# Transformer block with adaptive norms, two SwiGLU FFNs and retention-softmax mixing

A Trainium2 kernel in Tile, and a series of changes to it. Each change is traced through the code, then its result is given.

The kernel streams weight blocks from HBM through four `raws` buffers, splits each (all but `first_raw`) into an F32R high and low part on ACT and DVE, and sums three matmuls per block into PSUM banks. Eight banks are shared by the pools `psa` (four), `psm` (two) and `psd` (two). The first FFN's early chunks are computed in four groups of D-blocks while the conditioning vectors are reduced row by row on DVE, and partial sums are parked in SBUF by `to_parts` between groups. Generators such as `coming` and `pace["steps"]` are advanced at set points between visits or matmul pieces, so that conditioning work is interleaved with the products. Tracked data dependencies and slot releases order the engines; in `manual_schedule` blocks, PE, DVE and ACT also keep the order of the code.

## The inputs

The reference program's inputs, by name, type and shape:

~~~text
x: float32 [1, 256, 2048]
c: float32 [1, 2048]
w_ada: float32 [1, 2048, 18432]
b_ada: float32 [1, 18432]
norm_ffn1: float32 [1, 2048]
w_ffn1_gu: float32 [1, 2048, 11264]
w_ffn1_down: float32 [1, 5632, 2048]
norm_mix: float32 [1, 2048]
w_in: float32 [1, 2048, 13312]
w_ret_branch: float32 [1, 2048, 2048]
w_swa_branch: float32 [1, 2048, 2048]
w_out: float32 [1, 2048, 2048]
sinks: float32 [1, 32]
norm_ffn2: float32 [1, 2048]
w_ffn2_gu: float32 [1, 2048, 11264]
w_ffn2_down: float32 [1, 5632, 2048]
norm_final: float32 [2048]
~~~

## The kernel

This version passes the check below. Parts that the changes do not touch are left out, as marked.

~~~python
from contextlib import ExitStack
import numpy as np
import concourse.bass as bass
import concourse.tile as tile
from concourse import mybir
from concourse._compat import with_exitstack
F32 = mybir.dt.float32
F32R = mybir.dt.float32r
U16 = mybir.dt.uint16
AF = mybir.ActivationFunctionType
ALU = mybir.AluOpType
AX = mybir.AxisListType
PSUM = bass.MemoryType.PSUM
P = 128
S = 256
D = 2048
DFF = 5632
NT = S // P
KD = D // P
KF = DFF // P
CH = 512
KB = 4
EPS = 1e-6
RAWS = 4
EARLY = 8
RH, RDK, RDV = 8, 128, 256
QH, KVH, HD = 32, 8, 64
O_RQ, O_RK, O_RV, O_RG = 0, 1024, 2048, 4096
O_SQ, O_SK, O_SV, O_GR, O_GS = 6144, 8192, 8704, 9216, 11264
C_ID = 0
C_COS = C_ID + P
C_SIN = C_COS + NT * 64
C_MASK = C_SIN + NT * 64
C_DEC = C_MASK + 3 * P
C_END = C_DEC + RH * 2 * P
# ... lines 36 to 89 left out
):
# ... lines 91 to 93 left out
    one = ctx.enter_context(tc.tile_pool(name="one", bufs=1))
    raws = ctx.enter_context(tc.tile_pool(name="raws", bufs=RAWS))
    wsp = ctx.enter_context(tc.tile_pool(name="wsp", bufs=3))
    asp = ctx.enter_context(tc.tile_pool(name="asp", bufs=2))
    slots = ctx.enter_context(tc.tile_pool(name="slots", bufs=4))
    tmp = ctx.enter_context(tc.tile_pool(name="tmp", bufs=5))
    flat = ctx.enter_context(tc.tile_pool(name="flat", bufs=3))
    back = ctx.enter_context(tc.tile_pool(name="back", bufs=4))
    two = ctx.enter_context(tc.tile_pool(name="two", bufs=2))
    psa = ctx.enter_context(tc.tile_pool(name="psa", bufs=4, space=PSUM))
    psm = ctx.enter_context(tc.tile_pool(name="psm", bufs=2, space=PSUM))
    psd = ctx.enter_context(tc.tile_pool(name="psd", bufs=2, space=PSUM))
    HALF = -0.5
    uid = [0]
    def nm(s):
        uid[0] += 1
        return f"{s}_{uid[0]}"
    def acc_bank():
        return psa.tile([P, CH], F32, tag="acc", name=nm("pa"))
    def bank():
        return psm.tile([P, CH], F32, tag="ps", name=nm("ps"))
    def side_bank():
        return psd.tile([P, CH], F32, tag="pd", name=nm("pd"))
    def t512():
        return tmp.tile([P, CH], F32, tag="t512", name=nm("t"))
    def a512():
        return t512()
    def slot():
        return slots.tile([P, KD * S], F32, tag="slot", name=nm("slot"))
    def small(n, tag):
        return two.tile([P, n], F32, tag=tag, name=nm(tag))
    small_c = one.tile([P, C_DEC], F32, tag="small_c", name="small_c")
    ident = small_c[:, C_ID : C_ID + P]
    c_row = one.tile([P, D], F32, tag="row", name="c_row")[0:1, :]
    nc.sync.dma_start(c_row, c)
    b_rows = b_ada.rearrange("(k p) -> k p", p=P)
    rows = t512()
    def small_loads():
        nc.scalar.dma_start(ident, consts[:, C_ID : C_ID + P])
        nc.scalar.dma_start(rows[:, P : 2 * P], b_rows[:P])
        nc.scalar.dma_start(rows[:KD, :P], norm_ffn1[0].rearrange("(k p) -> k p", p=P))
        for i, src in enumerate((norm_mix, norm_ffn2)):
            nc.gpsimd.dma_start(
                rows[i * KD : (i + 1) * KD, 3 * P :], src[0].rearrange("(k p) -> k p", p=P)
            )
        nc.gpsimd.dma_start(rows[: 9 * KD - P, 2 * P : 3 * P], b_rows[P:])
    x_sb = one.tile([P, NT, D], F32, tag="x", name="x_sb")
    eps = one.tile([P, 1], F32, tag="eps", name="eps")
# ... lines 142 to 144 left out
    sink_b = one.tile([P, QH], F32, tag="sink", name="sink_b")
    cact = one.tile([P, D], F32, tag="cact", name="cact")
    def spread(j):
        pt = acc_bank()
        nc.tensor.matmul(pt, ones, c_row[:, j * CH : (j + 1) * CH], start=True, stop=True)
        nc.scalar.activation(cact[:, j * CH : (j + 1) * CH], pt, AF.Silu)
    gains = one.tile([P, 3, KD], F32, tag="gains", name="gains")
    bcols = one.tile([P, 9, KD], F32, tag="bcols", name="bcols")
    all_b = bcols.rearrange("p m k -> p (m k)")
    def columns_first():
        pt = bank()
        nc.tensor.transpose(pt[:, :KD], rows[:KD, :P], ident[:KD, :KD])
        nc.tensor.transpose(pt[:, P : 2 * P], rows[:, P : 2 * P], ident)
        nc.scalar.mul(gains[:, 0, :], pt[:, :KD], HALF)
        nc.scalar.copy(all_b[:, :P], pt[:, P : 2 * P])
    def columns_rest():
        pt = bank()
        n, at = 2 * KD, 9 * KD - P
        with tc.issue_after(newest[-1]):
            nc.tensor.transpose(pt[:, :n], rows[:n, 3 * P :], ident[:n, :n])
            nc.tensor.transpose(
                pt[:, P : P + at], rows[:at, 2 * P : 3 * P], ident[:at, :at]
            )
        nc.vector.tensor_copy(gains[:, 1:, :].rearrange("p g k -> p (g k)"), pt[:, :n])
        nc.vector.tensor_copy(all_b[:, P:], pt[:, P : P + at])
        for m in (4, 7):
            nc.vector.tensor_scalar_add(bcols[:, m, :], bcols[:, m, :], 1.0)
    modc = one.tile([P, 9, KD], F32, tag="modc", name="modc")
    AQ = 4
    def ada_load(m, k, w, loads=1):
        src = w_ada[(m * KD + k) * P : (m * KD + k + 1) * P, :]
        for i in range(loads):
            at = slice(i * D // loads, (i + 1) * D // loads)
            nc.sync.dma_start(w[:, at], src[:, at])
    def ada_pass(k, w, sums, q, passes=AQ):
        at = slice(q * D // passes, (q + 1) * D // passes)
        nc.vector.tensor_tensor_reduce(
            out=w[:, at],
            in0=w[:, at],
            in1=cact[:, at],
            scale=1.0,
            scalar=0.0,
            op0=ALU.mult,
            op1=ALU.add,
            accum_out=sums[:, k, q : q + 1],
        )
    def ada_sums():
        return two.tile([P, KD, AQ], F32, tag="sums", name=nm("sums"))
    def ada_end(m, ks, sums, i=None, passes=AQ):
        dest = modc[:, m, ks]
        if passes > 1:
            nc.vector.tensor_reduce(
                out=dest, in_=sums[:, ks, :passes], axis=AX.X, op=ALU.add
            )
            nc.vector.tensor_add(dest, dest, bcols[:, m, ks])
        else:
            nc.vector.tensor_add(dest, sums[:, ks, 0], bcols[:, m, ks])
        if i is not None:
            nc.vector.tensor_mul(dest, dest, gains[:, i, ks])
    def raw_row():
        raw = raws.tile([P, KB, CH], F32, tag="raw", name=nm("raw"))
        return raw.rearrange("p k n -> p (k n)")
    def two_rows(both=None):
        both = slot() if both is None else both
        turn = [both[:, :D], both[:, D:]]
        def place():
            turn.append(turn.pop(0))
            return turn[-1]
        return place
    def conditioning(outputs, place, behind):
        tiles = [(m, k) for m, _, _ in outputs for k in range(KD)]
        held = {}
        step = 0
        for m, gain, row in outputs:
            sums = ada_sums()
            for k in range(KD):
                for q in range(AQ):
                    for i in range(step // AQ, min((step + pace["ahead"]) // AQ + 1, len(tiles))):
                        if i not in held:
                            held[i] = place()
                            ada_load(*tiles[i], held[i])
                    if behind is not None and step < 2 * AQ:
                        with tc.issue_after(behind.ins):
                            ada_pass(k, held[step // AQ], sums, q)
                    else:
                        ada_pass(k, held[step // AQ], sums, q)
                    step += 1
                    if k == KD - 1 and q == AQ - 1:
                        ada_end(m, slice(0, KD), sums, gain)
                        if row is not None:
                            gate_out(m, row)
                    yield
    def gate_out(m, row):
        ps = bank()
        nc.tensor.transpose(ps[:KD, :P], modc[:, m, :], ident)
        flat = t512()[:KD, :P]
        nc.scalar.mul(flat, ps[:KD, :P], row)
        nc.gpsimd.dma_start(gate_d[m // 3].rearrange("(k p) -> k p", p=P), flat)
    def gate_row():
        return one.tile([P, D], F32, tag="row", name=nm("row"))
    gate_d = [tc.dram_tile([D], F32, name=f"gate_d{i}") for i in range(3)]
    def gate_load(row, m):
        return nc.gpsimd.dma_start(row, gate_d[m // 3][None, :].broadcast_to([P, D]))
    pace = {"steps": iter(()), "rate": 0.0, "due": 0.0, "behind": None}
    def set_pace(outputs, halves, place, ahead):
        assert next(pace["steps"], None) is None
        pace["steps"] = conditioning(outputs, place, pace["behind"])
        pace["rate"] = len(outputs) * KD * AQ / halves
        pace["due"] = 0.0
        pace["ahead"] = ahead
    def tick():
        pace["due"] += pace["rate"]
        while pace["due"] >= 1.0:
            pace["due"] -= 1.0
            next(pace["steps"], None)
    turns = []
    def turn_step():
        for one_turn in list(turns):
            if next(one_turn, turns) is turns:
                turns.remove(one_turn)
    def soon(one_turn):
        next(one_turn)
        turns.append(one_turn)
    side = []
    def step():
        while side:
            try:
                next(side[0])
                break
            except StopIteration:
                side.pop(0)
    def load(w, kb, c0):
        raw = raws.tile([P, KB, CH], F32, tag="raw", name=nm("raw"))
        nc.sync.dma_start(raw, w[c0 // CH, :, kb * KB : (kb + 1) * KB, :])
        return raw
    def products(banks, ah, al, wh, wl, starts, ends, halves=range(NT)):
        n = ah.shape[1]
        for j in range(n):
            first, last = starts and j == 0, ends and j == n - 1
            for t in halves:
                ts = slice(t * P, (t + 1) * P)
                ps = banks[t]
                nc.tensor.matmul(ps, ah[:, j, ts], wh[:, j, :], start=first, stop=False)
                nc.tensor.matmul(ps, al[:, j, ts], wh[:, j, :], start=False, stop=False)
                newest.append(
                    nc.tensor.matmul(
                        ps, ah[:, j, ts], wl[:, j, :], start=False, stop=last
                    ).ins
                )
                del newest[:-1]
    def split(pool, tag, src, n, hi_engine="act"):
        k = src.shape[1]
        hi = pool.tile([P, 2, n], F32R, tag=tag + "h", name=nm(tag + "h"))[:, :k, :]
        lo = pool.tile([P, 2, n], F32R, tag=tag + "l", name=nm(tag + "l"))[:, :k, :]
        cast.append(nc.scalar.copy(hi, src).ins)
        del cast[:-1]
        low.append(nc.vector.tensor_sub(lo, src, hi.bitcast(F32)).ins)
        del low[:-1]
        return hi, lo
    cast, low, newest = [], [], []
    def pair_tile():
        return asp.tile([P, 2, CH], F32, tag="a", name=nm("a"))
    class Held:
        def __init__(self):
            self.hi = one.tile([P, KD, S], F32R, tag="hh", name=nm("hh"))
            self.lo = one.tile([P, KD, S], F32R, tag="hl", name=nm("hl"))
        def pair(self, k2):
            return self.hi[:, 2 * k2 : 2 * k2 + 2, :], self.lo[:, 2 * k2 : 2 * k2 + 2, :]
    class Whole:
        def __init__(self, tiles):
            self.tiles = tiles
        def pair(self, k2, home=None):
# ... lines 317 to 325 left out
            return hi, lo
    def gemm_part(act, w, col0s, banks, kb, KT, ahead=None):
        pairs = [act.pair(kb * 2 + h) for h in range(2)]
        for i, c0 in enumerate(col0s):
            raw = None if ahead else load(w, kb, c0)
            for h in range(2):
                if ahead:
                    wh, wl = ahead[h]
                else:
                    wh, wl = split(wsp, "w", raw[:, 2 * h : 2 * h + 2, :], CH)
                ah, al = pairs[h]
                products(
                    banks[i], ah, al, wh, wl, kb + h == 0, kb * KB + 2 * h + 2 == KT
                )
                tick()
            turn_step()
    def gemm(act, w, col0s, KT=KD, ahead=None):
        banks = [[acc_bank() for _ in range(NT)] for _ in col0s]
        for kb in range(KT // KB):
            gemm_part(act, w, col0s, banks, kb, KT, None if kb else ahead)
            step()
        return banks
    def home_tile():
        return slots.tile([P, 2, KD * P], F32R, tag="slot", name=nm("home"))
    def views_of(home):
        return [home[:, i].rearrange("p (k n) -> p k n", n=CH) for i in range(2)]
    def home_views():
        return views_of(home_tile())
    def at_first_use(make):
        made = []
        def get():
            if not made:
                made.append(make())
            return made[0]
        return get
    def weight(w, kb, c0, home=None):
        raw = load(w, kb, c0)
        def part(h):
            src = raw[:, 2 * h : 2 * h + 2, :]
            if home is None:
                return split(wsp, "w", src, CH)
            hi, lo = (home[i][:, 2 * h : 2 * h + 2, :] for i in range(2))
            nc.scalar.copy(hi, src)
            nc.vector.tensor_sub(lo, src, hi.bitcast(F32))
            return hi, lo
        return part
    def weight_by_parts(w, kb, c0, home=None):
        raw = load(w, kb, c0)
        made = {}
        def high(h):
            if home is None:
                made[h] = [
                    wsp.tile([P, 2, CH], F32R, tag=tag, name=nm(tag)) for tag in ("wh", "wl")
                ]
            else:
                views = home()
                made[h] = [view[:, 2 * h : 2 * h + 2, :] for view in views]
            nc.scalar.copy(made[h][0], raw[:, 2 * h : 2 * h + 2, :])
        def low(h):
            hi, lo = made[h]
            pace["behind"] = nc.vector.tensor_sub(
                lo, raw[:, 2 * h : 2 * h + 2, :], hi.bitcast(F32)
            )
        return high, low, made
    def transpose_to(dest, src_of, n, ps=None):
        ps = ps or bank()
        for j in range(n):
            nc.tensor.transpose(ps[:, j * P : (j + 1) * P], src_of(j), ident)
        nc.any.tensor_copy(dest, ps[:, : n * P])
    def words(t):
        return t.bitcast(U16).rearrange("p (n i) -> p n i", i=2)
    def turn_by_dma(dest, src, pool=flat, tag="flat"):
        held = {}
        def apart():
            planes = pool.tile([P, CH], F32, tag=tag, name=nm("flat"))
            planes = planes.bitcast(U16).rearrange("p (i n) -> p i n", i=2)
            with tc.issue_after(cast[-1]):
                for i in range(2):
                    nc.scalar.copy(planes[:, i, :], words(src)[:, :, i])
            held["planes"] = planes
        def turn():
            turned = back.tile([P, 2, KB, P], U16, tag="back", name=nm("back"))
            nc.sync.dma_start_transpose(
                turned.rearrange("p i k n -> p (i k) n"),
                held["planes"].rearrange("p i n -> p (i n)"),
            )
            held["turned"] = turned
        into = dest.bitcast(U16).rearrange("p k (s i) -> p k s i", i=2)
        def together():
            with tc.issue_after(cast[-1]):
                for i in range(2):
                    nc.scalar.copy(into[:, :, :, i], held["turned"][:, i])
# ... lines 418 to 430 left out
    def flat_tile():
        return flat.tile([P, CH], F32, tag="flat", name=nm("flat"))
    def square_sum(dest, src, unread=side_bank):
        nc.scalar.activation(unread(), src, AF.Square, accum_out=dest)
    def root_table():
        nc.scalar.activation(small(1, "root"), eps, AF.Abs_reciprocal_sqrt)
    def mean_of_three(ssq, t):
        b = small(1, "base")
        nc.vector.tensor_reduce(
            out=b, in_=ssq[:, t * 4 : t * 4 + 3], axis=AX.X, op=ALU.add
        )
        nc.vector.tensor_scalar(
            out=b, in0=b, scalar1=1.0 / D, scalar2=EPS, op0=ALU.mult, op1=ALU.add
        )
        return b
    class Root:
        def __init__(self, ssq, t):
            self.base = mean_of_three(ssq, t)
            self.last = ssq[:, t * 4 + 3 : t * 4 + 4]
            self.r, self.v, self.q = (small(1, tag) for tag in ("rs1", "var", "rq1"))
        def root(self):
            nc.scalar.activation(
                self.r, self.last, AF.Abs_reciprocal_sqrt, bias=self.base, scale=1.0 / D
            )
        def mean(self):
            nc.vector.tensor_scalar(
                out=self.v, in0=self.last, scalar1=1.0 / D, scalar2=self.base,
                op0=ALU.mult, op1=ALU.add,
            )
        def near(self):
            nc.vector.scalar_tensor_tensor(
                out=self.q, in0=self.v, scalar=self.r, in1=self.r, op0=ALU.mult, op1=ALU.mult
            )
        def nearer(self):
            nc.vector.scalar_tensor_tensor(
                out=self.r, in0=self.q, scalar=-3.0, in1=self.r, op0=ALU.add, op1=ALU.mult
            )
        def all(self):
            for piece in (self.root, self.mean, self.near, self.nearer):
                piece()
            return self.r
    def modulated(h, k, src, m_shift):
        nc.scalar.activation(
            h, src, AF.Identity,
            bias=modc[:, m_shift, k : k + 1], scale=modc[:, m_shift + 1, k : k + 1],
        )
    def parts_of_h(held, k, h):
        h = h.rearrange("p (k s) -> p k s", s=S)
        nc.scalar.copy(held.hi[:, k : k + 2, :], h)
        nc.vector.tensor_sub(held.lo[:, k : k + 2, :], h, held.hi[:, k : k + 2, :].bitcast(F32))
    def add_gated(bank, t, c0, gate, ssq):
        y = t512()
        xs = x_sb[:, t, c0 : c0 + CH]
        nc.vector.tensor_mul(y, bank, gate[:, c0 : c0 + CH])
        nc.vector.tensor_add(xs, xs, y)
        ci = c0 // CH
        square_sum(ssq[:, t * 4 + ci : t * 4 + ci + 1], xs)
    def later(work, then=None, quick=False):
        (a0, t0, m0), (a1, t1, m1) = work
        order = [a0, a1, None, None, None, t0, t1, None, m0]
        for f in order[:7] + order[7 + quick :]:
            yield
            if f is not None:
                f()
        m1()
        if then is not None:
            then()
    def later_by_pairs(work):
        for apart, _, _ in work:
            apart()
        for _ in range(5):
            yield
        for a in range(0, len(work), 2):
            for which in (1, 2):
                yield
                for parts in work[a : a + 2]:
                    parts[which]()
# ... lines 508 to 517 left out
    def later_at_once(work):
        for which, steps in enumerate((4, 1, 0)):
            for parts in work:
                parts[which]()
            for _ in range(steps):
                yield
    def swiglu_up(banks_g, banks_u, tiles, ci, parts=None, by_dma=False):
        k0 = ci * KB
        dest = tiles[k0 // KD].rearrange("p (k s) -> p k s", s=S)
        kk = k0 % KD
        work = []
        for t in range(NT):
            s = t512()
            g, u = banks_g[t], banks_u[t]
            if parts is not None:
                nc.vector.tensor_add(s, g, parts[0][t])
                nc.vector.tensor_add(parts[1][t], u, parts[1][t])
# ... lines 535 to 537 left out
            if by_dma:
                work.append(turn_by_dma(dest[:, kk : kk + KB, t * P : (t + 1) * P], s))
                continue
            transpose_to(
                dest[:, kk : kk + KB, t * P : (t + 1) * P],
                lambda j: s[:, j * P : (j + 1) * P],
                KB,
            )
        if work:
            turns.append(later(work))
    def ffn_up(held, w, tiles, first, bg=None, turned=(), ahead=None):
        for ci in range(first, DFF // CH):
            bg = bg or gemm(held, w, [ci * CH])[0]
            bu = gemm(held, w, [DFF + ci * CH], ahead=ahead)[0]
            swiglu_up(bg, bu, tiles, ci, by_dma=ci in turned)
            bg = ahead = None
    ORDERED = {mybir.EngineType.PE, mybir.EngineType.DVE, mybir.EngineType.Activation}
    def spare_of(held):
        return [
            t[:, KD // 2 :, :].rearrange("p (k a) s -> p k (a s)", a=2)
            for t in (held.hi, held.lo)
        ]
    def down_product(act, w, gate, KT, spare, before, after):
        ssq = small(NT * 4, "ssq")
        banks = gemm(act, w, [0, CH], KT=KT)
        for i in range(2):
            for t in range(NT):
                add_gated(banks[i][t], t, i * CH, gate, ssq)
        c0s = [2 * CH, 3 * CH]
        banks = [[acc_bank() for _ in range(NT)] for _ in c0s]
        nb = KT // KB
        for kb in range(nb - 4):
            gemm_part(act, w, c0s, banks, kb, KT)
        with tc.manual_schedule(engines=ORDERED):
            a, b = nb - 2, nb - 1
            home = home_tile().rearrange("p i (h n) -> p (i h) n", h=2)
            pairs, late = {}, {}
            def place(kb, h):
                if kb >= a:
                    halves = home[:, (kb - a) * 2 + h].rearrange("p (i n) -> p i n", i=2)
                    return [halves[:, i] for i in range(2)]
                if kb == a - 1:
                    return None
                return [back.tile([P, CH], F32R, tag="back", name=nm("back")) for _ in range(2)]
            for kb in (a - 2, a - 1, a, b):
                wt = weight(w, kb, c0s[0])
                pairs[kb] = []
                for h in range(2):
                    pairs[kb].append(act.pair(kb * 2 + h, place(kb, h)))
                    products(
                        banks[0], *pairs[kb][h], *wt(h), kb + h == 0, kb == b and h == 1
                    )
                n = {a - 2: a - 2, a - 1: a, a: b, b: a - 1}[kb]
                wt = weight(
                    w, n, c0s[1], spare if n == a - 2 else None if n < a else home_views()
                )
                late[n] = [(n, h, wt(h)) for h in range(2)]
            steps = [step for kb in (a - 2, a, a - 1, b) for step in late[kb]]
            def last(t, which):
                for kb, h, (wh, wl) in which:
                    products(
                        banks[1], *pairs[kb][h], wh, wl, kb + h == 0, kb == b and h == 1, [t]
                    )
            last(0, steps)
            before()
            root_table()
# ... lines 604 to 606 left out
            def gated(t):
                y[t] = t512()
                nc.vector.tensor_mul(y[t], banks[1][t], gate[:, c0 : c0 + CH])
            def added(t):
                xs = x_sb[:, t, c0 : c0 + CH]
                nc.vector.tensor_add(xs, xs, y[t])
            def squared(t):
                square_sum(
                    ssq[:, t * 4 + 3 : t * 4 + 4], x_sb[:, t, c0 : c0 + CH], flat_tile
                )
# ... lines 617 to 621 left out
    ORDER = """
# ... lines 623 to 630 left out
    ON_ACT = (2, 3, 3, 3, 2, 3, 3, 3)
    def into_norm(m_shift, w, c0, c1):
# ... lines 633 to 635 left out
        parts = {}
        def before():
            wt = weight(w, 0, c0, home_views())
            for h in range(2):
                parts[0, h] = wt(h)
        def after(roots, adding, tail):
            gated, added, squared = adding
            wide = {"w1": weight_by_parts(w, 1, c0)}
# ... lines 644 to 647 left out
            def norm(t, kb):
                xn[t, kb] = flat_tile()
                xs = x_sb[:, t, kb * CH : (kb + 1) * CH]
                nc.vector.tensor_scalar(
                    out=xn[t, kb], in0=xs, scalar1=roots[t].r, scalar2=HALF,
                    op0=ALU.mult, op1=ALU.mult,
                )
            def turn(t, kb):
                ps[t, kb] = bank(), side_bank()
                for j in range(KB):
                    js = slice(j * P, (j + 1) * P)
                    to = ps[t, kb][j >= ON_ACT[t * 4 + kb]]
                    nc.tensor.transpose(to[:, js], xn[t, kb][:, js], ident)
# ... lines 661 to 680 left out
            def of_held(t, kb):
                ks, ts = slice(kb * KB, (kb + 1) * KB), slice(t * P, (t + 1) * P)
                h4 = hs[t, kb].rearrange("p (k s) -> p k s", s=P)
                return h4, held.hi[:, ks, ts], held.lo[:, ks, ts]
            def high(t, kb):
                h4, hi, _ = of_held(t, kb)
                nc.scalar.copy(hi, h4)
            def low(t, kb):
                h4, hi, lo = of_held(t, kb)
                nc.vector.tensor_sub(lo, h4, hi.bitcast(F32))
            def head(t, kb, h):
                if not banks:
                    banks.extend(acc_bank() for _ in range(NT))
                k2 = kb * 2 + h
                products(
                    banks, *held.pair(k2), *parts[kb, h], k2 == 0, 2 * k2 + 2 == KD, [t]
                )
# ... lines 698 to 703 left out
            for word in ORDER:
                name = word.rstrip("0123456789")
                if word[0] in "wx":
                    of, h, low_part = word[:-2], int(word[-2]), word[-1] == "d"
                    wide[of][low_part](h)
                    if low_part and of != "x":
                        parts[int(of[1]), h] = wide[of][2][h]
                elif name in whole:
                    whole[name](int(word[len(name) :]))
                else:
                    block[name](*map(int, word[len(name) :]))
            ahead.update(wide["x"][2])
        return held, banks, ahead, before, after
    gu, dn = w_ffn1_gu[0], w_ffn1_down[0]
    held = Held()
    part = [slot() for _ in range(3)]
    tiles = [slot(), part[0]]
    ring = [tiles[0][:, :D], tiles[0][:, D:]]
    beside = [pair_tile() for _ in range(2)]
    behind = [[back.tile([P, CH], F32, tag="back", name=nm("back")) for _ in range(NT)] for _ in range(2)]
    def part_of(n):
        if n < 2:
            return behind[n]
        if n >= 14:
            return [beside[n - 14][:, t, :] for t in range(NT)]
        at = ((n - 2) % 4) * NT * CH
        return [part[(n - 2) // 4][:, at + t * CH : at + (t + 1) * CH] for t in range(NT)]
    early = [ada_sums() for _ in range(2)]
    rows_of = {}
    def place(m, k):
        if k < 1:
            rows_of[m, k] = raw_row()
        else:
            ring.append(ring.pop(0))
            rows_of[m, k] = ring[-1]
        ada_load(m, k, rows_of[m, k], 2 if k < 2 else 1)
    firsts = (2 * EARLY - 1, 2 * EARLY - 2)
    def first_tile(i, k):
        n = firsts[i]
        c0 = (n % 2) * DFF + (n // 2) * CH
        at = 2 * i + k
        nc.sync.dma_start(first_raw[:, at, :], gu[c0 // CH, :, k, :])
    for t in range(NT):
        nc.sync.dma_start(x_sb[:, t, :], x[0, t * P : (t + 1) * P, :])
    small_loads()
    place(1, 0)
    place(0, 0)
    first_raw = raws.tile([P, KB, CH], F32, tag="raw", name=nm("raw"))
    for n in range(2):
        first_tile(n, 0)
    place(1, 1)
    place(0, 1)
    for n in range(2):
        first_tile(n, 1)
    ssq = small(NT * 4, "ssq")
    r = small(NT, "rs2")
    def square(t, ci, on_act):
        dest = ssq[:, t * 4 + ci : t * 4 + ci + 1]
        xs = x_sb[:, t, ci * CH : (ci + 1) * CH]
        if on_act:
            square_sum(dest, xs, flat_tile)
            return
        nc.vector.tensor_tensor_reduce(
            out=flat_tile(), in0=xs, in1=xs, scale=1.0, scalar=0.0,
            op0=ALU.mult, op1=ALU.add, accum_out=dest,
        )
    def turned_x(k0):
        xn = [t512()[:, : 2 * P] for _ in range(NT)]
        for t in range(NT):
            nc.scalar.mul(xn[t], x_sb[:, t, k0 * P : (k0 + 2) * P], r[:, t : t + 1])
        turned = [bank()[:, :S] for _ in range(2)]
        for i in range(2):
            for t in range(NT):
                nc.tensor.transpose(
                    turned[i][:, t * P : (t + 1) * P], xn[t][:, i * P : (i + 1) * P], ident
                )
        return turned
    def group(ks, passes=2):
        for k0 in ks[::2]:
            for k in (k0, k0 + 1):
                for m in (1, 0):
                    if (m, k) not in rows_of:
                        place(m, k)
                    for q in range(passes):
                        ada_pass(k, rows_of[m, k], early[m], q, passes)
                    yield
            for m in (1, 0):
                ada_end(m, slice(k0, k0 + 2), early[m], 0 if m else None, passes)
            h = t512()
            for i, src in enumerate(turned_x(k0)):
                modulated(h[:, i * S : (i + 1) * S], k0 + i, src, 0)
            parts_of_h(held, k0, h)
    banks, moved = {}, set()
    for n, one_bank in zip(firsts, (acc_bank, side_bank)):
        banks[n] = [one_bank() for _ in range(NT)]
    def end_of(m, k):
        dest = modc[:, m, k : k + 1]
        nc.vector.scalar_tensor_tensor(
            out=dest, in0=early[m][:, k, 0:1], scalar=early[m][:, k, 1:2],
            in1=bcols[:, m, k : k + 1], op0=ALU.add, op1=ALU.add,
        )
        if m:
            nc.vector.tensor_mul(dest, dest, gains[:, 0, k : k + 1])
    def whole_products(k, h):
        for i, n in enumerate(firsts):
            for t in range(NT):
                nc.tensor.matmul(
                    banks[n][t], h[:, k * S + t * P : k * S + (t + 1) * P],
                    first_raw[:, 2 * i + k, :], start=k == 0, stop=k == 1,
                )
    with tc.manual_schedule(engines=ORDERED):
        spread(0)
        spread(1)
        square(0, 0, True)
        spread(2)
        for ci in (1, 2, 3):
            square(0, ci, False)
        square(1, 0, True)
# ... lines 822 to 826 left out
        root_table()
        ada_pass(0, rows_of[1, 0], early[1], 0, 2)
        v, q = small(NT, "rvar"), small(NT, "rq2")
        nc.vector.tensor_reduce(
            out=v, in_=ssq.rearrange("p (t c) -> p t c", t=NT), axis=AX.X, op=ALU.add
        )
        nc.vector.tensor_scalar(
            out=v, in0=v, scalar1=1.0 / D, scalar2=EPS, op0=ALU.mult, op1=ALU.add
        )
        nc.scalar.activation(r, v, AF.Abs_reciprocal_sqrt)
        ada_pass(0, rows_of[1, 0], early[1], 1, 2)
        nc.vector.tensor_mul(q, r, r)
        nc.vector.tensor_mul(q, q, v)
        nc.vector.scalar_tensor_tensor(
            out=r, in0=q, scalar=-3.0, in1=r, op0=ALU.add, op1=ALU.mult
        )
        nc.vector.tensor_scalar_add(bcols[:, 1, :], bcols[:, 1, :], 1.0)
        first_x = turned_x(0)
        ada_pass(0, rows_of[0, 0], early[0], 0, 2)
        end_of(1, 0)
        ada_pass(0, rows_of[0, 0], early[0], 1, 2)
        end_of(0, 0)
        h = t512()
        modulated(h[:, :S], 0, first_x[0], 0)
        whole_products(0, h)
        for m in (1, 0):
            for i in range(2):
                ada_pass(1, rows_of[m, 1], early[m], i, 2)
            end_of(m, 1)
        modulated(h[:, S:], 1, first_x[1], 0)
        parts_of_h(held, 0, h)
        whole_products(1, h)
    bounds = (0, 2, 6, 12, 16)
    groups = [range(a, b) for a, b in zip(bounds, bounds[1:])]
    chunks = list(range(2 * EARLY))
    def load_blocks(n, ks):
        raw = raws.tile([P, KB, CH], F32, tag="raw", name=nm("raw"))
        c0 = (n % 2) * DFF + (n // 2) * CH
        nc.sync.dma_start(raw[:, : len(ks), :], gu[c0 // CH, :, ks[0] : ks[-1] + 1, :])
        return raw
    def visit(n, ks, ends, ticks=False):
        starts = n not in banks
        if starts:
            banks[n] = [acc_bank() for _ in range(NT)]
        raw_of = [(load_blocks(n, part), part) for part in (ks[:KB], ks[KB:]) if part]
        pieces = [
            (raw[:, a : a + 2, :], part[a : a + 2])
            for raw, part in raw_of
            for a in range(0, len(part), 2)
        ]
        for raw, part in pieces:
            a, b = part[0] - ks[0], part[-1] + 1 - ks[0]
            hl = slice(part[0], part[-1] + 1)
            wh, wl = split(wsp, "w", raw[:, : len(part), :], CH)
            products(
                banks[n],
                held.hi[:, hl, :],
                held.lo[:, hl, :],
                wh,
                wl,
                starts and a == 0,
                b == len(ks) and ends,
            )
            if ticks:
                tick()
    def to_parts(n):
        for p, b in zip(part_of(n), banks.pop(n)):
            if n in moved:
                nc.vector.tensor_add(p, p, b)
            else:
                nc.scalar.copy(p, b)
        moved.add(n)
    ROWS_FFN1 = [(2, None, 0.5), (4, 1, None), (3, None, None)]
    row_ring = []
    def place_row():
        return row_ring[0]() if row_ring else raw_row()
    for g, ks in enumerate(groups):
        final = g == len(groups) - 1
        if final:
            set_pace(ROWS_FFN1, 32 * 192 // 32, place_row, 1)
        order = chunks if (len(groups) - g) % 2 else chunks[::-1]
        coming = iter(()) if final else group(groups[g + 1], 1 if g == 0 else 2)
        due = 0 if final else 2 * len(groups[g + 1])
        stay = () if final else order[-2:]
        for i, n in enumerate(order):
            if g == 0 and n in firsts:
                continue
            visit(n, ks, n not in stay, final)
            if final:
                turn_step()
            last = len(order) - 2
            if g == 0:
                by = [min(due, -(-j * due // 12)) for j in (i - 2, i - 1)]
                by = by[1] - by[0]
            else:
                by = (i + 1) * due // last - i * due // last if i < last else i == last
            for _ in range(by + (g == 0 and i == last)):
                next(coming, None)
            if g == 0 and i in (2, 3):
                to_parts(firsts[i - 2])
            if g == 0 and i == 3:
                columns_rest()
            if n in stay:
                continue
            if not final:
                to_parts(n)
            elif n % 2:
                swiglu_up(
                    banks.pop(n - 1),
                    banks.pop(n),
                    tiles,
                    n // 2,
                    (part_of(n - 1), part_of(n)),
                    n // 2 % 2 == 1,
                )
    gate = gate_row()
    tiles.append(slot())
    row_ring.append(two_rows())
    pace["rate"] = (192 - 32) / 117
    pace["ahead"] = AQ
    ffn_up(held, gu, tiles, EARLY, turned=range(EARLY, DFF // CH))
    gate_in = gate_load(gate, 2)
    wi = w_in[0]
    held, head, ahead, *calls = into_norm(3, wi, O_SK, O_SV)
    down_product(Whole(tiles), dn, gate, KF, spare_of(held), *calls)
    x_d = tc.dram_tile([NT, P, D], F32, name="x_d")
    for t in range(NT):
        nc.gpsimd.dma_start(x_d[t], x_sb[:, t, :])
    soft = one.tile([P, NT * D], F32, tag="x", name="soft")
    planes_of = one.tile([P, D], F32, tag="row", name="planes_of")
    RATE_SOFT, RATE_AFTER = 0.25, 0.95
    row_ring.clear()
    set_pace([(7, 2, None), (6, None, None), (5, None, 1.0)], 192 / 0.95, place_row, 2)
    def rows_beside():
        for _ in range(7):
            yield
        row_ring.append(two_rows(one.tile([P, 2 * D], F32, tag="x", name="rows_x")))
        pace["ahead"] = AQ
    def in_chunk(c0):
        return gemm(held, wi, [c0])[0]
    with tc.issue_after(gate_in.ins):
        nc.gpsimd.dma_start(small_c[:, C_COS:], consts[:, C_COS:C_DEC])
        nc.gpsimd.dma_start(sink_b, sinks.broadcast_to([P, QH]))
    kvs = slot()
    skt = kvs[:, : KVH * S].rearrange("p (h s) -> p h s", h=KVH)
    sv = kvs[:, KVH * S : KVH * S + NT * CH].rearrange("p (t n) -> p t n", t=NT)
    b = head
    work = []
    for t in range(NT):
        for g in range(2):
# ... lines 977 to 982 left out
            )
            work.append(
                turn_by_dma(skt[:, g * 4 : g * 4 + 4, t * P : (t + 1) * P], kd)
            )
# ... lines 987 to 992 left out
    QUADS, HQ = QH // 4, 4
# ... lines 994 to 1052 left out
    def quad_apart():
        with tc.issue_after(cast[-1]):
            for a in range(2):
                src = logits[:, 2 * a : 2 * a + 2, :].rearrange("p h n -> p (h n)")
                for i in range(2):
                    nc.scalar.copy(planes[:, a, i, :], words(src)[:, :, i])
# ... lines 1059 to 1069 left out
    def quad_together(turned):
        for a in range(2):
            into = turned_p[:, 2 * a : 2 * a + 2].rearrange("p h b q -> p (h b q)")
            with tc.issue_after(low[-1]):
                for i in range(2):
                    nc.vector.tensor_copy(
                        words(into)[:, :, i], turned[a][:, i * 2 * W3 : (i + 1) * 2 * W3]
                    )
# ... lines 1078 to 1092 left out
    def softmax_heads():
        turned = {}
        for at in range(4 * (QUADS + 1) + 2):
# ... lines 1096 to 1104 left out
            if part == 3 and g >= 1:
                quad_together(turned.pop(g - 1))
                if g == QUADS:
                    dec.append(one.tile([P, D], F32, tag="row", name="dec"))
# ... lines 1109 to 1119 left out
        def asking(ci=ci):
            asked.add(ci)
            if ci == 0:
                pace["rate"] = RATE_SOFT
                side.append(softmax_heads())
# ... lines 1125 to 1205 left out
    def gates(p):
        sg = slot().rearrange("p (g i t n) -> p g i t n", g=2, i=2, t=NT)
        for g, off in ((0, O_GR), (1, O_GS)):
            for i in range(2):
                b = in_chunk(off + (2 * p + i) * CH)
                for t in range(NT):
                    nc.scalar.activation(sg[:, g, i, t, :], b[t], AF.Sigmoid)
        return sg
# ... lines 1214 to 1252 left out
    x_sb = one.tile([P, NT, D], F32, tag="x", name="x_sb")
# ... lines 1254 to 1263 left out
    gf = one.tile([P, KD * S], F32, tag="hh", name="gf")[:, :D]
    spare = one.tile([P, 2, KD * P], F32R, tag="hl", name="spare")
# ... lines 1266 to 1270 left out
            def scaled(ci):
                cs = slice(ci * CH, (ci + 1) * CH)
                if ci != 1:
                    nc.vector.tensor_mul(o[ci], x_sb[:, t, cs], gf[:, cs])
                else:
                    nc.vector.scalar_tensor_tensor(
                        out=o[ci], in0=x_sb[:, t, cs], scalar=HALF, in1=gf[:, cs],
                        op0=ALU.mult, op1=ALU.mult,
                    )
# ... lines 1280 to 1301 left out
_INS = [
# ... lines 1303 to 1320 left out
_BY_CHUNK = [
# ... lines 1322 to 1330 left out
_OUTS = [((1, S, D), "float32")]
def kernel(**inputs):
# ... lines 1333 to 1347 left out
    for name, v in given.items():
        a = _np.ascontiguousarray(v)
        arrays[f"in_{name}_dram"] = a
        args.append(
            nc.dram_tensor(
# ... lines 1353 to 1355 left out
    for i, (shape, dtype) in enumerate(_OUTS):
        dt = _mybir.dt.from_np(_np.dtype(dtype))
        args.append(nc.dram_tensor(f"out_{i}_dram", shape, dt, kind="ExternalOutput").ap())
# ... lines 1359 to 1364 left out
~~~

## The check

Each version is built for the chip and then run in the instruction-level simulator with its race detector on. The run must end, and the outputs must be finite and agree with the reference within bounds. A version can fail by a data race (a PSUM bank conflict among them), a semaphore race, a deadlock, NaN or inf, wrong values, a read of memory that it has not written, or a refusal by the build. The simulator fills memory that was never written with NaN and refuses most reads of bytes that still belong to an earlier tile. Tile gives a tile its slot at its first write; tiles of one tag take their slots in the order in which the code first writes them, while other ready work may be reordered; a deadlock over slots is found when the kernel is built.

## Change 1, to the kernel above

~~~diff
--- before.py
+++ after.py
@@ -160,11 +160,8 @@
     def columns_rest():
         pt = bank()
         n, at = 2 * KD, 9 * KD - P
-        with tc.issue_after(newest[-1]):
-            nc.tensor.transpose(pt[:, :n], rows[:n, 3 * P :], ident[:n, :n])
-            nc.tensor.transpose(
-                pt[:, P : P + at], rows[:at, 2 * P : 3 * P], ident[:at, :at]
-            )
+        nc.tensor.transpose(pt[:, :n], rows[:n, 3 * P :], ident[:n, :n])
+        nc.tensor.transpose(pt[:, P : P + at], rows[:at, 2 * P : 3 * P], ident[:at, :at])
         nc.vector.tensor_copy(gains[:, 1:, :].rearrange("p g k -> p (g k)"), pt[:, :n])
         nc.vector.tensor_copy(all_b[:, P:], pt[:, P : P + at])
         for m in (4, 7):
@@ -761,7 +758,7 @@
         dest = ssq[:, t * 4 + ci : t * 4 + ci + 1]
         xs = x_sb[:, t, ci * CH : (ci + 1) * CH]
         if on_act:
-            square_sum(dest, xs, flat_tile)
+            square_sum(dest, xs)
             return
         nc.vector.tensor_tensor_reduce(
             out=flat_tile(), in0=xs, in1=xs, scale=1.0, scalar=0.0,
@@ -856,6 +853,7 @@
         modulated(h[:, S:], 1, first_x[1], 0)
         parts_of_h(held, 0, h)
         whole_products(1, h)
+    columns_rest()
     bounds = (0, 2, 6, 12, 16)
     groups = [range(a, b) for a, b in zip(bounds, bounds[1:])]
     chunks = list(range(2 * EARLY))
@@ -910,6 +908,7 @@
         stay = () if final else order[-2:]
         for i, n in enumerate(order):
             if g == 0 and n in firsts:
+                to_parts(n)
                 continue
             visit(n, ks, n not in stay, final)
             if final:
@@ -922,10 +921,6 @@
                 by = (i + 1) * due // last - i * due // last if i < last else i == last
             for _ in range(by + (g == 0 and i == last)):
                 next(coming, None)
-            if g == 0 and i in (2, 3):
-                to_parts(firsts[i - 2])
-            if g == 0 and i == 3:
-                columns_rest()
             if n in stay:
                 continue
             if not final:
~~~

The change calls columns_rest once, right after the first scheduled block and without issue_after, sends the ACT squares to side_bank, and moves to_parts for firsts to the skipped iterations. Two things are to be checked: whether the psd slots taken by square are released before banks[14] is first written, and whether columns_rest obtains its psm slot and reads rows only after they are loaded.

`square_sum(dest, xs)` now takes its unread output from `side_bank`, a tag with two slots. Such a tile has one accessor, the ACT write itself, so it is released when that activation ends. `banks[14]` is named earlier, but its first write is a matmul in `whole_products(0, h)`. That matmul reads `h` from `modulated(h[:, :S], 0, first_x[0], 0)`, which stands behind the squares on an ordered ACT, so both slots are back by then. The matmul has `start=k == 0`, and the Trainium skill (PSUM — Partial Sum Buffer) says that such a matmul overwrites.

`columns_rest` needs one of two `ps` slots. `first_x[0]` and `first_x[1]` are released by their `modulated` calls, neither of which waits for it. Its transposes read `rows[:32, 384:]` and `rows[:16, 256:384]`, the very regions that the gpsimd DMAs of `small_loads` write, so the tracked dependency makes PE wait for them. The still empty `newest` is no longer indexed.

At `i` = 0 and 1, `to_parts` empties chunks 15 and 14 before `visit` reaches chunk 13.

Verdict: it passes the check.

Result: the version passed the check.

## Change 2, on top of change 1

~~~diff
--- before.py
+++ after.py
@@ -790,9 +790,7 @@
             for i, src in enumerate(turned_x(k0)):
                 modulated(h[:, i * S : (i + 1) * S], k0 + i, src, 0)
             parts_of_h(held, k0, h)
-    banks, moved = {}, set()
-    for n, one_bank in zip(firsts, (acc_bank, side_bank)):
-        banks[n] = [one_bank() for _ in range(NT)]
+    banks, moved = {n: [acc_bank() for _ in range(NT)] for n in firsts}, set()
     def end_of(m, k):
         dest = modc[:, m, k : k + 1]
         nc.vector.scalar_tensor_tensor(
@@ -853,7 +851,6 @@
         modulated(h[:, S:], 1, first_x[1], 0)
         parts_of_h(held, 0, h)
         whole_products(1, h)
-    columns_rest()
     bounds = (0, 2, 6, 12, 16)
     groups = [range(a, b) for a, b in zip(bounds, bounds[1:])]
     chunks = list(range(2 * EARLY))
~~~

The change gives both chunks in firsts their banks from acc_bank and removes the columns_rest() call that follows the first scheduled block. Two things are to be checked: whether the four psa slots are free for these banks after spread and again for the first visit, and whether gains[:, 1:, :] and all_b[:, P:] are written before ada_end reads them.

Each `spread(j)` takes one `acc` tile, whose only reader is its Silu activation, so each of these `psa` slots comes back once its part of `cact` is written. `banks[15]` and `banks[14]` then need 2 + 2 = 4 slots, which is `bufs=4`. In the version it starts from, `to_parts(n)` runs for both at `i` = 0 and 1, ahead of the first `visit`, and its ACT copies give the slots back. The first place holds.

`columns_first` writes `gains[:, 0, :]` and `all_b[:, :P]`. The rest is written in `columns_rest`, whose one call is the deleted line. `ROWS_FFN1` contains `(4, 1, None)`, so the 128th conditioning step enters `ada_end` with gain 1, and `nc.vector.tensor_mul(dest, dest, gains[:, i, ks])` reads `gains[:, 1, :]`, which nothing has written.

`bcols[:, 4, :]` also lacks its added 1.0, but that is initialised memory and a silent error. `all_b[:, P:]` is row 8 of `bcols`, while the first two `set_pace` lists name only 2, 4, 3 and 7, 6, 5. The read of `gains` is met first.

Verdict: it reads memory that it has not written, or goes out of bounds.

Result: the version read memory that it had not written, or went out of bounds.

~~~text
RuntimeError: Attempt to read data for sbuf tensor gains_104 (id: 14) accessed memory that's uninitialized
~~~

## Change 3, to the kernel above

~~~diff
--- before.py
+++ after.py
@@ -211,19 +211,52 @@
             turn.append(turn.pop(0))
             return turn[-1]
         return place
+    def half_rows(both):
+        turn = [both[:, i * D // 2 : (i + 1) * D // 2] for i in range(4)]
+        def place():
+            turn.append(turn.pop(0))
+            return turn[-1]
+        return place
+    def half_load(m, k, half, w):
+        rows = slice((m * KD + k) * P, (m * KD + k + 1) * P)
+        nc.gpsimd.dma_start(w, w_ada[rows, half * D // 2 : (half + 1) * D // 2])
+    def half_pass(k, w, sums, q):
+        at = slice(q % 2 * CH, (q % 2 + 1) * CH)
+        nc.vector.tensor_tensor_reduce(
+            out=w[:, at], in0=w[:, at], in1=cact[:, q * CH : (q + 1) * CH],
+            scale=1.0, scalar=0.0, op0=ALU.mult, op1=ALU.add,
+            accum_out=sums[:, k, q : q + 1],
+        )
     def conditioning(outputs, place, behind):
         tiles = [(m, k) for m, _, _ in outputs for k in range(KD)]
-        held = {}
+        held, apart = {}, {}
         step = 0
         for m, gain, row in outputs:
             sums = ada_sums()
             for k in range(KD):
                 for q in range(AQ):
-                    for i in range(step // AQ, min((step + pace["ahead"]) // AQ + 1, len(tiles))):
-                        if i not in held:
-                            held[i] = place()
-                            ada_load(*tiles[i], held[i])
-                    if behind is not None and step < 2 * AQ:
+                    if pace["ring"] is None:
+                        for i in range(
+                            step // AQ, min((step + pace["ahead"]) // AQ + 1, len(tiles))
+                        ):
+                            if i not in held:
+                                held[i] = place()
+                                ada_load(*tiles[i], held[i])
+                    else:
+                        first = step // AQ not in held and not apart
+                        for i in range(step // 2, min(step // 2 + 4, 2 * len(tiles))):
+                            if i // 2 not in held and i not in apart:
+                                apart[i] = pace["ring"]()
+                                half_load(*tiles[i // 2], i % 2, apart[i])
+                        if first:
+                            pace["hold"] = 4
+                            pace["done"] -= 1
+                            yield
+                    early = behind is not None and step < 2 * AQ
+                    if step // AQ not in held:
+                        with tc.issue_after(low[-1]):
+                            half_pass(k, apart[step // 2], sums, q)
+                    elif early:
                         with tc.issue_after(behind.ins):
                             ada_pass(k, held[step // AQ], sums, q)
                     else:
@@ -245,7 +278,7 @@
     gate_d = [tc.dram_tile([D], F32, name=f"gate_d{i}") for i in range(3)]
     def gate_load(row, m):
         return nc.gpsimd.dma_start(row, gate_d[m // 3][None, :].broadcast_to([P, D]))
-    pace = {"steps": iter(()), "rate": 0.0, "due": 0.0, "behind": None}
+    pace = {"steps": iter(()), "rate": 0.0, "due": 0.0, "behind": None, "ring": None, "hold": 0, "done": 0}
     def set_pace(outputs, halves, place, ahead):
         assert next(pace["steps"], None) is None
         pace["steps"] = conditioning(outputs, place, pace["behind"])
@@ -253,9 +286,13 @@
         pace["due"] = 0.0
         pace["ahead"] = ahead
     def tick():
+        if pace["hold"]:
+            pace["hold"] -= 1
+            return
         pace["due"] += pace["rate"]
-        while pace["due"] >= 1.0:
+        while pace["due"] >= 1.0 and not pace["hold"]:
             pace["due"] -= 1.0
+            pace["done"] += 1
             next(pace["steps"], None)
     turns = []
     def turn_step():
@@ -557,15 +594,24 @@
             t[:, KD // 2 :, :].rearrange("p (k a) s -> p k (a s)", a=2)
             for t in (held.hi, held.lo)
         ]
-    def down_product(act, w, gate, KT, spare, before, after):
+    def down_product(act, w, gate, KT, spare, before, after, ring=None):
         ssq = small(NT * 4, "ssq")
-        banks = gemm(act, w, [0, CH], KT=KT)
+        nb = KT // KB
+        banks = [[acc_bank() for _ in range(NT)] for _ in range(2)]
+        for kb in range(nb):
+            if ring is not None and kb == 5:
+                pace["ring"] = half_rows(ring)
+                pace["rate"] = (192 - pace["done"]) / (4 * (nb - 5) + 4 * (nb - 4) - 4 - 6 - 3)
+                pace["due"] = 0.0
+            if ring is not None and kb == nb - 1:
+                pace["hold"] = 6
+            gemm_part(act, w, [0, CH], banks, kb, KT)
+            step()
         for i in range(2):
             for t in range(NT):
                 add_gated(banks[i][t], t, i * CH, gate, ssq)
         c0s = [2 * CH, 3 * CH]
         banks = [[acc_bank() for _ in range(NT)] for _ in c0s]
-        nb = KT // KB
         for kb in range(nb - 4):
             gemm_part(act, w, c0s, banks, kb, KT)
         with tc.manual_schedule(engines=ORDERED):
@@ -894,7 +940,8 @@
             if n in moved:
                 nc.vector.tensor_add(p, p, b)
             else:
-                nc.scalar.copy(p, b)
+                with tc.issue_after(cast[-1]):
+                    nc.scalar.copy(p, b)
         moved.add(n)
     ROWS_FFN1 = [(2, None, 0.5), (4, 1, None), (3, None, None)]
     row_ring = []
@@ -922,11 +969,13 @@
                 by = (i + 1) * due // last - i * due // last if i < last else i == last
             for _ in range(by + (g == 0 and i == last)):
                 next(coming, None)
-            if g == 0 and i in (2, 3):
-                to_parts(firsts[i - 2])
-            if g == 0 and i == 3:
-                columns_rest()
-            if n in stay:
+            if g == 0:
+                for m in {2: firsts[:1], 3: (order[2], firsts[1])}.get(i, order[i - 1 : i]):
+                    if m not in stay:
+                        to_parts(m)
+                if i == 3:
+                    columns_rest()
+            if n in stay or g == 0:
                 continue
             if not final:
                 to_parts(n)
@@ -941,14 +990,16 @@
                 )
     gate = gate_row()
     tiles.append(slot())
-    row_ring.append(two_rows())
+    rows_slot = slot()
+    row_ring.append(two_rows(rows_slot))
     pace["rate"] = (192 - 32) / 117
     pace["ahead"] = AQ
     ffn_up(held, gu, tiles, EARLY, turned=range(EARLY, DFF // CH))
     gate_in = gate_load(gate, 2)
     wi = w_in[0]
     held, head, ahead, *calls = into_norm(3, wi, O_SK, O_SV)
-    down_product(Whole(tiles), dn, gate, KF, spare_of(held), *calls)
+    down_product(Whole(tiles), dn, gate, KF, spare_of(held), *calls, ring=rows_slot)
+    pace["ring"] = None
     x_d = tc.dram_tile([NT, P, D], F32, name="x_d")
     for t in range(NT):
         nc.gpsimd.dma_start(x_d[t], x_sb[:, t, :])
~~~

The change loads later conditioning rows as halves on the gpsimd queue during down_product, adds holds to tick, and delays the first group's to_parts by one visit. Two things are to be checked: whether half_rows hands out only bytes of rows_slot whose ada_pass has already been issued, and whether all conditioning steps are done when set_pace next asserts it.

With `ahead` at 1, step 31 already places conditioning row 8 in `raws`, so `two_rows(rows_slot)` starts at row 9 and odd rows lie in `rows_slot[:, :D]`. The final group does 32 steps. Then 48 ticks in `ffn_up` and 20 in `kb` 0 to 4, at 160/117 each, give 92 more, so `kb == 5` finds 124 done. Step 123 left rows 30 and 31 held; row 31, `(4, 15)`, is unread in `[:, :D]`.

Step 124 runs `i` over 62 to 65. Halves 64 and 65 are not held, and `half_rows` starts at byte 0 of the slot, so both are loaded over row 31. The loads are traced before its `ada_pass`, so the four passes reduce row `(3, 0)` into `modc[:, 4, 15]`. They also write products back through `out=w[:, at]`, so `half_pass` multiplies row 32 by `cact` twice and spoils `modc[:, 3, 0]`.

At the second place, 68 steps at 68/39 per tick fit in 52 − 6 = 46 ticks. Every step runs, two of the results being wrong.

Verdict: it gives wrong values.

Result: the version gave wrong values.

~~~text
output 0 (1, 256, 2048): relative error 1.917e-01 (under 2e-2 is asked for); farthest at (0, 216, 1291): -19.94220542907715 for 3.3740758895874023
~~~

## Change 4, to the kernel above

~~~diff
--- before.py
+++ after.py
@@ -922,11 +922,13 @@
                 by = (i + 1) * due // last - i * due // last if i < last else i == last
             for _ in range(by + (g == 0 and i == last)):
                 next(coming, None)
-            if g == 0 and i in (2, 3):
-                to_parts(firsts[i - 2])
-            if g == 0 and i == 3:
-                columns_rest()
-            if n in stay:
+            if g == 0:
+                for m in {2: firsts[:1], 3: (order[2], firsts[1])}.get(i, order[i - 1 : i]):
+                    if m not in stay:
+                        to_parts(m)
+                if i == 3:
+                    columns_rest()
+            if n in stay or g == 0:
                 continue
             if not final:
                 to_parts(n)
~~~

The change delays to_parts in the first group by one visit, so that each chunk's banks are copied out after the next chunk's products. Two things are to be checked: whether the four psa slots suffice while two chunks' banks are held at once, and whether every chunk outside stay reaches to_parts exactly once before the second group.

In the first group `order` is 15 down to 0. `banks[15]` holds two of the four `psa` slots, and `banks[14]` lies in `psd`. At `i` = 2, chunk 13 takes the other two, then `to_parts(15)` frees a pair. At `i` = 3, chunk 12 takes that pair, then chunk 13 is copied out. From `i` = 4 on, the visit of `order[i]` uses the pair of `order[i - 2]`, whose copy was traced at `i - 1`. That ACT copy depends only on its own chunk's products and a part tile whose slot is free, so no visit waits for work behind it. Two chunks times two banks is exactly four.

The dictionary gives 15 at `i` = 2, then 13 and 14 at `i` = 3. After that `order[i - 1 : i]` gives 12 at `i` = 4 down to 2 at `i` = 14, and 1 at `i` = 15, which `stay` rejects. That is 14 calls, one per chunk outside `stay`, and `or g == 0` skips the old call.

Chunks 1 and 0 end the group holding four slots. The second group visits 0 first and frees its pair before chunk 2 needs one.

Verdict: it passes the check.

Result: the version passed the check.

## Change 5, on top of change 1

~~~diff
--- before.py
+++ after.py
@@ -734,11 +734,9 @@
             ring.append(ring.pop(0))
             rows_of[m, k] = ring[-1]
         ada_load(m, k, rows_of[m, k], 2 if k < 2 else 1)
-    firsts = (2 * EARLY - 1, 2 * EARLY - 2)
-    def first_tile(i, k):
-        n = firsts[i]
+    def first_tile(n, k):
         c0 = (n % 2) * DFF + (n // 2) * CH
-        at = 2 * i + k
+        at = 2 * n + k
         nc.sync.dma_start(first_raw[:, at, :], gu[c0 // CH, :, k, :])
     for t in range(NT):
         nc.sync.dma_start(x_sb[:, t, :], x[0, t * P : (t + 1) * P, :])
@@ -790,9 +788,7 @@
             for i, src in enumerate(turned_x(k0)):
                 modulated(h[:, i * S : (i + 1) * S], k0 + i, src, 0)
             parts_of_h(held, k0, h)
-    banks, moved = {}, set()
-    for n, one_bank in zip(firsts, (acc_bank, side_bank)):
-        banks[n] = [one_bank() for _ in range(NT)]
+    banks, moved = {n: [acc_bank() for _ in range(NT)] for n in range(2)}, set()
     def end_of(m, k):
         dest = modc[:, m, k : k + 1]
         nc.vector.scalar_tensor_tensor(
@@ -802,11 +798,11 @@
         if m:
             nc.vector.tensor_mul(dest, dest, gains[:, 0, k : k + 1])
     def whole_products(k, h):
-        for i, n in enumerate(firsts):
+        for n in range(2):
             for t in range(NT):
                 nc.tensor.matmul(
                     banks[n][t], h[:, k * S + t * P : k * S + (t + 1) * P],
-                    first_raw[:, 2 * i + k, :], start=k == 0, stop=k == 1,
+                    first_raw[:, 2 * n + k, :], start=k == 0, stop=k == 1,
                 )
     with tc.manual_schedule(engines=ORDERED):
         spread(0)
@@ -907,7 +903,7 @@
         due = 0 if final else 2 * len(groups[g + 1])
         stay = () if final else order[-2:]
         for i, n in enumerate(order):
-            if g == 0 and n in firsts:
+            if g == 0 and n < 2:
                 to_parts(n)
                 continue
             visit(n, ks, n not in stay, final)
~~~

The change makes chunks 0 and 1, rather than firsts, the ones computed early, with all four banks from acc_bank and to_parts at the end of the first group. Two things are to be checked: whether visit can obtain psa slots while banks[0] and banks[1] await to_parts, and whether coming still runs to its end although the last two iterations skip it.

`banks[0]` and `banks[1]` take 2 + 2 = 4 slots in `whole_products`, all of `psa`, so the matmuls of chunk 15 must wait for a release. The last accessor of `banks[1]` is `nc.scalar.copy(p, b)` in `to_parts`, traced at `i` = 14. It lies outside the `manual_schedule` block and needs only finished matmuls and `behind[1]`; the four `behind` tiles fit `back` with `bufs=4`. It is ready work that no visit blocks, so it can be issued while the visits wait, and the slots return. Both chunks enter `moved`, so the second group opens new banks and adds.

`group(groups[1], 1)` yields 4 × 2 = 8 times, and its last `parts_of_h` runs in the ninth `next`. The extra `next` at `i == last`, 14, is skipped. With f(j) = min(8, ceil(8j/12)), iteration `i` advances f(i−1) − f(i−2). Over `i` = 0 to 13 this sums to f(12) − f(−2) = 8 − (−1) = 9, since j = −2 rounds to −1 at `i` = 0. `coming` ends, and blocks 2 to 5 of `held` are written.

Verdict: it passes the check.

Result: the version passed the check.

## Change 6, on top of change 5

~~~diff
--- before.py
+++ after.py
@@ -911,7 +911,7 @@
                 turn_step()
             last = len(order) - 2
             if g == 0:
-                by = [min(due, -(-j * due // 12)) for j in (i - 2, i - 1)]
+                by = [min(due, -(-(j - 1) * due // 12)) for j in (i, i + 1)]
                 by = by[1] - by[0]
             else:
                 by = (i + 1) * due // last - i * due // last if i < last else i == last
~~~

The change shifts by one iteration the formula that sets how many steps of coming each visit in the first group advances. Two things are to be checked: whether each row of ring is read by its ada_pass before place reloads it, and whether coming is advanced often enough for parts_of_h to write every block of held.hi and held.lo that the second group reads.

`place` alternates two halves of `tiles[0]` for every `k` of 1 or more. In `group`, each `place(m, k)` is followed in the same step by the `ada_pass` on the row just placed, and that half is placed again only two rows later. The reload is traced behind the read and the tracked dependency holds it back. The formula moves steps in time without reordering them, so this place holds.

`group(groups[1], 1)` yields 4 × 2 = 8 times. Behind the eighth yield stand `ada_end` for blocks 4 and 5, `turned_x(4)` and `parts_of_h(held, 4, h)`, so a ninth `next` is needed. With f(j) = min(8, ceil(8j/12)), iteration `i` now advances f(i) − f(i−1). Over `i` = 0 to 13 that is f(13) − f(−1) = 8 − 0 = 8. The extra `next` belongs to `i == last`, 14, where `n` is 1 and the loop takes `continue`.

The second group then rebinds `coming`. Its first visit, chunk 0 over blocks 2 to 5, reads `held.hi[:, 4:6, :]` in its second piece, and nothing has written those bytes.

Verdict: it reads memory that it has not written, or goes out of bounds.

Result: the version read memory that it had not written, or went out of bounds.

~~~text
RuntimeError: Attempt to read data for sbuf tensor hh_3_112 (id: 17) accessed memory that's uninitialized
~~~
